# A change to a kernel

A Trainium2 kernel in raw Bass. Each change is traced through the code before it is run; then its result is given, and at the end why.

## The inputs

From the reference program:

~~~python
D_MODEL = 1024
BATCH = 1
SEQ = 512
DEPTH = 2
DEC_BATCH = 8
DEC_SEQ = 8
PAST_LEN = 512
PAGE_SIZE = 128
HEAD_DIM = 64
N_ATTN_HEADS = 8
D_ATTN = N_ATTN_HEADS * HEAD_DIM
D_CONV = D_MODEL - D_ATTN
D_MIX = D_ATTN + D_CONV
D_IN = 3 * D_ATTN + 2 * D_CONV
CONV_WIDTH = 31
CONV_HIST = CONV_WIDTH - 1
DIL_PAIRS = ((128, 1), (512, 4), (2048, 16))
WINDOW_MAX = max(w for w, _ in DIL_PAIRS)
QBLOCK = 128
ROT_DIM = HEAD_DIM // 4
ROPE_THETA = 500000.0
D_FF = -(-8 * D_MODEL // (3 * 256)) * 256
DN_ALPHA = (2 * DEPTH) ** 0.25
DN_BETA = (8 * DEPTH) ** -0.25
LN_EPS = 1e-5
NEG_INF = -1e30
kernel_name = 'hymba_dilated_conformer_decoder_step'
_drawn_inputs = setup_inputs
def setup_inputs(seed: int = 0) -> dict:
    key = jax.random.key(seed)
    ks = jax.random.split(key, 26)
    f32 = jnp.float32
    def nrm(k, shape, scale):
        return jax.random.normal(k, shape, f32) * scale
    buf = min(WINDOW_MAX, PAST_LEN)
    col_scale = jnp.ones((D_IN,), f32).at[2 * D_ATTN:3 * D_ATTN].set(DN_BETA)
    return {
        'x_prompt': nrm(ks[0], (BATCH, SEQ, D_MODEL), 1.0),
        'x_sample': nrm(ks[1], (DEC_BATCH, DEC_SEQ, D_MODEL), 1.0),
        'cache_k': nrm(ks[2], (DEPTH, DEC_BATCH, buf, N_ATTN_HEADS, HEAD_DIM), 1.0),
        'cache_v': nrm(ks[3], (DEPTH, DEC_BATCH, buf, N_ATTN_HEADS, HEAD_DIM), 1.0),
        'state_conv': nrm(ks[4], (DEPTH, DEC_BATCH, CONV_HIST, D_CONV), 0.5),
        'c_prompt': nrm(ks[5], (BATCH, D_MODEL), 1.0),
        'c_sample': nrm(ks[6], (DEC_BATCH, D_MODEL), 1.0),
        'w_in': nrm(ks[7], (DEPTH, D_MODEL, D_IN), D_MODEL ** -0.5) * col_scale,
        'conv_w': nrm(ks[8], (DEPTH, CONV_WIDTH, D_CONV), CONV_WIDTH ** -0.5),
        'conv_b': nrm(ks[9], (DEPTH, D_CONV), 0.02),
        'conv_ln_g': 1.0 + nrm(ks[10], (DEPTH, D_CONV), 0.05),
        'conv_ln_b': nrm(ks[11], (DEPTH, D_CONV), 0.02),
        'beta_attn': 1.0 + nrm(ks[12], (DEPTH, D_ATTN), 0.05),
        'beta_conv': 1.0 + nrm(ks[13], (DEPTH, D_CONV), 0.05),
        'w_out': nrm(ks[14], (DEPTH, D_MIX, D_MODEL), D_MIX ** -0.5 * DN_BETA),
        'ln1_g': 1.0 + nrm(ks[15], (DEPTH, D_MODEL), 0.05),
        'ln1_b': nrm(ks[16], (DEPTH, D_MODEL), 0.02),
        'w_gate': nrm(ks[17], (DEPTH, D_MODEL, D_FF), D_MODEL ** -0.5),
        'w_up': nrm(ks[18], (DEPTH, D_MODEL, D_FF), D_MODEL ** -0.5),
        'w_down': nrm(ks[19], (DEPTH, D_FF, D_MODEL), D_FF ** -0.5 * DN_BETA),
        'ln2_g': 1.0 + nrm(ks[20], (DEPTH, D_MODEL), 0.05),
        'ln2_b': nrm(ks[21], (DEPTH, D_MODEL), 0.02),
        'w_ada': nrm(ks[22], (DEPTH, D_MODEL, 6 * D_MODEL), 0.5 * D_MODEL ** -0.5),
        'b_ada': nrm(ks[23], (DEPTH, 6 * D_MODEL), 0.02),
    }
def setup_inputs(seed=0):
    import zlib
    import numpy as np
    out = dict(_drawn_inputs(seed))
    spreads = {}
    factors = {'conv_b': 8.0, 'conv_ln_g': 8.0, 'conv_ln_b': 31.539, 'beta_attn': 8.0, 'beta_conv': 8.0}
    for name, (base, spread) in spreads.items():
        noise = np.random.default_rng([zlib.crc32(name.encode()), seed]).standard_normal(out[name].shape)
        drawn = base * np.exp(spread * noise) if base else spread * noise
        out[name] = jnp.asarray(drawn.astype(out[name].dtype))
    for name, factor in factors.items():
        out[name] = (out[name] * factor).astype(out[name].dtype)
    return out
~~~

## The kernel

This version passes the check below. Parts that the changes do not touch are left out, as marked.

~~~python
from contextlib import ExitStack
import numpy as np
import concourse.bass as bass
from concourse import mybir
F32 = mybir.dt.float32
F32R = mybir.dt.float32r
ACT = mybir.ActivationFunctionType
ALU = mybir.AluOpType
P = 128
D = 1024
DEPTH = 2
SEQ = 512
NB, NT = 8, 8
# ... lines 14 to 17 left out
KT = D // P
# ... lines 19 to 21 left out
CT = DA // P
FF = 2816
FT = FF // P
CW = 31
HIST = CW - 1
PAST = 512
NVEC = CT * CW + 5 * CT + 4 * KT
EPS = 1e-5
# ... lines 30 to 36 stand in the diff
QB = SEQ // P
UNIT = KT * P
NR, NW = 2, 3
N_IN, N_OUT, N_GU = 2 * CT + 3 * CT, KT, 2 * FT
DN_K = (8, 8, 6)
N_DN = KT * len(DN_K)
OUT0 = N_IN
# ... lines 44 to 46 left out
QKV0 = 2 * CT
Z_IN = 0
Z_OUT = Z_IN + N_IN // 2
# ... lines 50 to 52 left out
PLAIN = 2
FAST = FT - PLAIN
# ... lines 55 to 65 left out
def piece(l, u):
    l, u = l + u // UL, u % UL
    return l * PIECES + (u if u < GP else u - DN0 + GP + Q * FAST)
# ... lines 69 to 87 left out
NG = P // GW
SECTIONS = 6 * DEPTH
QUAD = NG * 512
QUADS = 4 * SECTIONS
FIRST = 8
# ... lines 93 to 116 left out
CENTRED = ((0, 3), (3, 5), (5, 6), (6, 7), (7, 8))
NCEN = len(CENTRED)
TW, TG = 96, 6
PER = dict(h_f=2 * KT, hs_f=2 * KT, h_hi=2 * KT, h_lo=2 * KT, x_hat=2 * KT, ln_done=2 * KT,
           rope_done=2 * CT, vt_ps=2 * CT, vnat_ready=2 * CT, q_zero=1, qz_ready=2 * CT,
           s_ps=2 * QB * CT, s_free=2 * QB * CT, exp_ready=2 * QB * CT, rden_ready=CT, es_ready=2 * QB * CT,
           pt_ps=2 * QB * CT, pt_ready=2 * QB * CT, o_ps=CT, o_free=CT,
           ss_ps=CT, nms_ready=CT, exps_ready=CT, rdens_ready=CT, pts_ps=CT, pts_ready=2 * CT, os_ps=CT, os_ready=CT,
           ost_ps=CT, o_done=2 * CT, hist=16, hist_zero=1,
           conv_done=CT, c_sum=1, c_mean=1, c_cent=CT, c_sq=CT, c_rows=1, c_rows_sb=1, c_var=1, c_sd=1, c_rcol=1, c_spread=1,
# ... lines 127 to 133 stand in the diff
        self.eng, self.sem, self.n = eng, sem, 0
    def of(self, ins):
        ins.then_inc(self.sem, 1)
        self.n += 1
        return self.n
    def wait(self, n):
        if n:
            self.eng.wait_ge(self.sem, n)
    def link(self, ins):
        self.wait(self.of(ins))
    def restart(self):
        if self.n:
            self.wait(self.n)
            self.eng.sem_clear(self.sem)
            self.n = 0
def need(eng, sem, n):
    if n > 0:
        eng.wait_ge(sem, n)
def trunk(nc, xT, cT, ba_d, w_ada, w_mix, w_dn, kc_d, vc_d, st_d, vec_d, rope_d, eye_d, mp_d, msc_d, msn_d,
          y_d, k_d, v_d, cp_d, cs_d):
    with ExitStack() as ctx:
        def sb(name, shape, dt=F32, where=ctx):
            return where.enter_context(nc.sbuf_tensor("sb_" + name, shape, dt))
# ... lines 157 to 162 left out
        z_free = [ctx.enter_context(nc.semaphore(f"z_free{j}")) for j in range(2)]
        x_in = [ctx.enter_context(nc.semaphore(f"x_in{j}")) for j in range(4)]
        big_in = [ctx.enter_context(nc.semaphore(f"big_in{j}")) for j in range(FIRST)]
# ... lines 166 to 168 left out
        def nth(l, name, k):
            return l * PER[name] + k + 1
# ... lines 171 to 194 left out
        ring = sb("ring", [P, 2, QUAD])
        with ExitStack() as a:
            cache_a = sb("cache_a", [P, 2, QUAD], where=a)
            pad = sb("pad", [P, KT // 2 * 2 * T - 2 * QUAD], where=a)
            cache_b = sb("cache_b", [P, 2, QUAD], where=a)
        with ExitStack() as a:
            mean_h = sb("mean_h", [P, T], where=a)
            sq_h = sb("sq_h", [P, KT, T], where=a)
            acc_h = sb("acc_h", [P, T], where=a)
            a_hi = sb("a_hi", [P, FT, T], F32R, where=a)
        h = sb("h", [P, KT, 2, T], F32R)
        h_hi, h_lo = h[:, :, 0, :], h[:, :, 1, :]
        with ExitStack() as a:
            big = sb("big", [P, FIRST, QUAD], where=a)
            c_raw = sb("c_raw", [P, KT, NC_], where=a)
            pick = sb("pick", [P, NC_], where=a)
        with ExitStack() as a:
            qk = sb("qk", [P, 2 * CT, T], where=a)
            vT = sb("vT", [P, CT, T], where=a)
            vnat = sb("vnat", [P, QB + 1, DA], where=a)
            with ExitStack() as b:
# ... lines 216 to 222 stand in the diff
                sg = sb("sg", [P, T], where=b)
            with ExitStack() as b:
# ... lines 225 to 231 left out
            with ExitStack() as b:
                taps = sb("taps", [P, 2, NB // 2, NT, CW], where=b)
            with ExitStack() as b:
                sqm = sb("sqm", [P, CT, T], where=b)
            E = sb("E", [P, 2, E_ALL], where=a)
            with ExitStack() as b:
# ... lines 238 to 243 stand in the diff
                ada_o = sb("ada_o", [P, 512], where=b)
            with ExitStack() as b:
                Os = sb("Os", [P, 2, P], where=b)
            PTs = sb("PTs", [P, QB + 1, P], where=a)
        with ExitStack() as a:
            tt = sb("tt", [P, 4, KT // 2, 2, H], F32R, where=a)
            with ExitStack() as b:
                sb("ahead_hf", [P, FT - KT, T], where=b)
                hf = sb("hf", [P, KT, T], where=b)
            with ExitStack() as b:
                a_lo = sb("a_lo", [P, FT, T], F32R, where=b)
            af = sb("af", [P, FT, T], where=a)
# ... lines 256 to 259 left out
            w_two = sb("w_two", [P, 2, UNIT], where=a)
# ... lines 261 to 267 left out
        SQ, MEAN, ACC = (sq_x, sq_h), (mean_x, mean_h), (acc_x, acc_h)
        ps = ctx.enter_context(nc.psum_tensor("ps", [P, 8, 512], F32))
        A_AT = [(k + FT - 4 * (KT // 2)) % FT for k in range(FT)]
        raws = [w_raw[:, 0], w_raw[:, 1], w_two[:, 0], w_two[:, 1]]
        sel = eye[:].rearrange("p (g c) -> p g c", g=NG)[:, :, 0:NC_]
        Z = [ps[:, 0:2, 0:H], ps[:, 2:4, 0:H]]
        Z_THIRD = ps[:, 4:6, 0:H]
        FIRST_ACC = [ps[:, 6 + j, 0:2 * P] for j in range(2)]
        FIRST_COLS = [ps[:, 6 + j, 2 * P:2 * P + 2 * NC_].rearrange("p (s c) -> p s c", s=2) for j in range(2)]
        first_rows = [ada_o[:, j * 2 * P:(j + 1) * 2 * P] for j in range(2)]
        C_SUM, C_STAT, O_STAT = ps[:, 2:4, 0:H], ps[:, 6:8, 0:H], ps[:, 4:6, 0:H]
        C_COLS, M_COLS = ps[0:TW, 6, H + 32:H + 32 + TG], ps[0:TW, 4, H + 32:H + 32 + 2 * TG]
        MEAN_PS, REST_PS = ps[:, 6:8, 512 - H:512], ps[:, 6:8, 0:H]
        ROWS_PS = RSTD_PS = ps[:, 4:6, 0:H]
        COLS_PS = ps[0:TW, 5, H + 32:H + 32 + 2 * TG]
# ... lines 283 to 285 left out
        def halves(t):
            return t.rearrange("p (h n) -> p h n", h=2)
        def by_seq(t):
            return t.rearrange("p (b t) -> p b t", b=NB)
        def section(l, j):
            return mod[:, MOD_AT[l * 6 + j]]
        def z_taken(l, z0, k):
            return l * ZL + z0 + k + 1
        def quad_at(n):
            if n < FIRST:
                return big[:, n], big_in[n], 16
            seq = (n - FIRST) // 2 if n < 16 else 9 + (n - 16) // 2
            return ring[:, n % 2], r_in[n % 2], 16 * (seq + 1)
        def cache_at(l, what, p):
            if (what, p) in (("k", 2), ("v", 3)):
                return cache_a, ca_in, 16 * (2 * l + (what == "v") + 1)
# ... lines 302 to 304 left out
            return ring, r_in, 16 * (seq + 1)
# ... lines 306 to 320 left out
        def made(eng, l, i):
            if i < PLAIN:
                eng.wait_ge(z_free[1], z_taken(l, Z_GU, i))
            else:
                eng.wait_ge(s["a_f"], fast(l, i) + 1)
# ... lines 326 to 338 left out
        block = ctx.enter_context(nc.Block())
        @block.sync
        def _(sp):
            def fetch(l, u):
                if u < DN0:
                    n, src = UNIT, w_mix[l, u]
                else:
                    m, r = divmod(u - DN0, len(DN_K))
                    n, k0 = DN_K[r] * P, sum(DN_K[:r]) * P
                    src = w_dn[l, m, :, k0:k0 + n]
                need(sp, s["lo_ready"], raw_freed[l, u])
                sp.dma_start(raws[RAW_OF[l, u]][:, 0:n], src).then_inc(w_in[RAW_OF[l, u]], 16)
            def fetch_quad(n):
                dst, sem, _ = quad_at(n)
                if n >= FIRST:
                    need(sp, s["ada_used"], n - 1 if n >= FIRST + 2 else 0)
                sp.dma_start(dst, w_ada[n]).then_inc(sem, 16)
            def fetch_cache(l, what, p):
                buf, sems, _ = cache_at(l, what, p)
                src = (kc_d if what == "k" else vc_d)[l, p]
                for j in range(2):
                    sp.dma_start(buf[:, j], src[:, j]).then_inc(sems[j], 16)
            for dst, src in first_consts:
                sp.dma_start(dst, src).then_inc(s["first_consts"], 16)
            def fetch_x(j):
                part = slice(2 * j, 2 * j + 2)
                sp.dma_start(x[:, part], xT[:, part]).then_inc(x_in[j], 16)
# ... lines 366 to 375 left out
            fetch_x(2)
            fetch_quad(5)
# ... lines 378 to 383 stand in the diff
                if u == 1:
                    need(sp, s["vec_used"], l)
                    sp.dma_start(vec[:], vec_d[l]).then_inc(s["vec_in"], 16)
                if l == 0:
                    for n, at in IN_QUADS.items():
                        if u == (max(3, IN_QUADS[n - 2] + 5) if n - 2 in IN_QUADS else 1):
                            fetch_quad(n)
                    for n in range(GU_QUAD0, QUADS):
# ... lines 392 to 398 stand in the diff
                    sp.wait_ge(z_free[1], z_taken(l, Z_IN, CT - 1))
                    sp.wait_ge(s["hist_zero"], l + 1)
                    sp.dma_start(cp_d[l], uP[:, :, SEQ:SEQ + HIST]).then_inc(s["cv_st"], 16)
                    sp.wait_ge(s["hist"], nth(l, "hist", 15))
                    sp.dma_start(cs_d[l], uS[:, :, :, NT:NT + HIST]).then_inc(s["cv_st"], 16)
                if u == (14 if l == 0 else 5):
                    sp.wait_ge(s["ada_used"], 16 if l == 0 else QUADS)
                    fetch_cache(l, "k", 0)
                if u == QKV0 + 9:
                    sp.wait_ge(s["ss_ps"], nth(l, "ss_ps", 0))
                    fetch_cache(l, "v", 0)
                if u == QKV0 + 12:
                    sp.wait_ge(s["os_ps"], nth(l, "os_ps", 0))
                    fetch_cache(l, "k", 1)
                if u == QKV0 + 15:
                    sp.wait_ge(s["ss_ps"], nth(l, "ss_ps", 1))
                    fetch_cache(l, "v", 1)
                    sp.wait_ge(s["w_used"], piece(l, N_IN))
                    fetch_cache(l, "k", 2)
                    fetch_cache(l, "k", 3)
                if u == QKV0 + 16:
                    sp.wait_ge(s["os_ps"], nth(l, "os_ps", 1))
                    fetch_cache(l, "v", 2)
                    sp.wait_ge(s["ss_ps"], nth(l, "ss_ps", 2))
                    fetch_cache(l, "v", 3)
                if l == 0:
                    for n, (at, _) in OUT_QUADS.items():
                        if u == at + 2:
# ... lines 427 to 438 stand in the diff
                        fetch(l, u)
                    around(l, u)
            for k in range(0, KT, 2):
# ... lines 442 to 449 stand in the diff
                eng.wait_ge(s["first_mod"], 2 * (kt + 1))
                eng.wait_ge(x_in[kt // 2], 16)
            else:
                eng.wait_ge(s["x_hat"], (2 * l + q - 1) * KT + kt + 1)
        @block.gpsimd
        def _(pool):
            st = Steps(pool, s["pool_steps"])
            def modulate(l, q):
                for kt in range(KT):
                    hs, xs = by_seq(hf[:, kt % HF, SEQ:T]), by_seq(x[:, kt, SEQ:T])
                    x_ready(pool, l, q, kt)
                    st.link(nc.gpsimd.tensor_tensor(hs, xs, h_mul[:, kt, 1:].unsqueeze(2).to_broadcast([P, NB, NT]), ALU.mult))
                    nc.gpsimd.tensor_tensor(hs, hs, h_add[:, kt, 1:].unsqueeze(2).to_broadcast([P, NB, NT]), ALU.add)\
                        .then_inc(s["hs_f"], 1)
                st.restart()
            def spread_queries(l, p):
                pool.wait_ge(s["rope_done"], nth(l, "rope_done", 2 * p))
# ... lines 467 to 472 left out
            for l in range(DEPTH):
                modulate(l, 0)
                pool.wait_ge(s["w_used"], piece(l, 0) + 1)
                nc.gpsimd.memset(uP[:, :, 0:HIST], 0.0).then_inc(s["hist_zero"], 1)
# ... lines 477 to 479 left out
                for q, z0 in enumerate((Z_OUT, Z_DN)):
                    for m in range(1, KM):
                        pool.wait_ge(z_free[m % 2], z_taken(l, z0, m // 2))
                        st.wait(st.n)
# ... lines 484 to 489 stand in the diff
        def _(act):
            def split(l, u):
                l, u = l + u // UL, u % UL
                if l >= DEPTH:
                    return
                n = piece(l, u)
                act.wait_ge(w_in[RAW_OF[l, u]], landed_at[l, u])
                need(act, s["w_used"], freed(n, 2))
                nc.scalar.activation(w_hi[:, slot(n):slot(n) + 2, :], w_raw[:, u % 2, :].rearrange("p (h n) -> p h n", h=2), ACT.Copy)\
                    .then_inc(s["hi_ready"], 1)
            def split_quarter(l, i, j):
# ... lines 501 to 507 left out
                nc.scalar.activation(w_hi[:, slot(n)], quarter_source(i, j), ACT.Copy).then_inc(s["hi_ready"], 1)
            def token_sum_high(l, t, ready):
                act.wait_ge(s["t_f"], nth(l, "t_f", ready))
                nc.scalar.activation(tt[:, t, :, 0], part_of(t), ACT.Copy).then_inc(s["t_hi"], 1)
            def multiplied(l, i, j):
                act.wait_ge(s["w_used"], quarter(l, i, j) + 1)
            def a_high(l, k):
# ... lines 515 to 517 left out
                nc.scalar.activation(a_hi[:, A_AT[k]], af[:, k], ACT.Copy).then_inc(s["a_hi"], 1)
            def computed(l, u):
                act.wait_ge(s["w_used"], piece(l, u) + 1)
            def scaled(l, q, kt):
                x_ready(act, l, q, kt)
                nc.scalar.activation(hf[:, kt % HF, 0:SEQ], x[:, kt, 0:SEQ], ACT.Identity, scale=h_mul[:, kt, 0:1],
                                     bias=h_add[:, kt, 0:1]).then_inc(s["h_f"], 1)
            def high(l, q, k):
                act.wait_ge(s["h_f"], nth(l, "h_f", q * KT + k))
                act.wait_ge(s["hs_f"], nth(l, "hs_f", q * KT + k))
                nc.scalar.activation(h_hi[:, k, :], hf[:, k % HF, :], ACT.Copy).then_inc(s["h_hi"], 1)
# ... lines 529 to 537 left out
            def first_modulate():
                for n in range(KT):
                    act.wait_ge(s["ada_used"], n + 1)
                    need(act, s["first_t"], n - 1)
                    nc.scalar.activation(first_rows[n % 2], FIRST_ACC[n % 2], ACT.Copy).then_inc(s["first_sb"], 1)
# ... lines 543 to 549 left out
            def squares(l, q, c):
                act.wait_ge(s["ln_cent"], nth(l, "ln_cent", NCEN * q + c))
                if c >= 3:
                    k = CENTRED[c][0]
                    act.wait_ge(z_free[k % 2], z_taken(l, (Z_OUT, Z_DN)[q], k // 2))
                part = slice(*CENTRED[c])
                nc.scalar.activation(SQ[q][:, part], x[:, part], ACT.Square).then_inc(s["ln_sq"], 1)
            def norm_first(l, q):
                act.wait_ge(s["ln_sum"], nth(l, "ln_sum", 2 * q))
                nc.scalar.activation(halves(MEAN[q][:]), MEAN_PS, ACT.Copy, scale=1.0 / (KM * P)).then_inc(s["ln_mean"], 1)
            def norm_last(l, q):
                squares(l, q, NCEN - 1)
                act.wait_ge(s["ln_rows"], nth(l, "ln_rows", q))
# ... lines 563 to 568 stand in the diff
                act.wait_ge(s["ada_used"], KT * (k + 1))
                need(act, s["ada_t"], k - 1)
                nc.scalar.activation(turn_buffer(k), ps[:, ADA_BANK[k], :], ACT.Copy).then_inc(s["ada_sb"], 1)
            def exps(l, p):
                for i in range(2 * QB):
                    q, e = divmod(i, 2)
# ... lines 575 to 577 left out
                    nc.scalar.activation(blk, blk, ACT.Exp, bias=nm8[p % 2][:, c:c + 1], scale=-1.0,
                                         accum_out=den8[p % 2][:, c:c + 1]).then_inc(s["exp_ready"], 1)
            def shares(l, p, e):
                act.wait_ge(s["rden_ready"], nth(l, "rden_ready", p))
                for q in range(QB):
                    c = q * 2 + e
                    blk = E[:, e, E_OFF[q]:E_OFF[q] + (q + 1) * P]
                    nc.scalar.activation(blk, blk, ACT.Copy, scale=rden8[p % 2][:, c:c + 1]).then_inc(s["es_ready"], 1)
            def turned(l, p, j0, j1):
                need(act, s["o_ps"], l * CT + p)
                for j in range(j0, j1):
# ... lines 589 to 591 left out
                    nc.scalar.activation(PT[:, e, PT_OFF[k]:PT_OFF[k] + n], ps[:, 6 + j % 2, 0:n], ACT.Copy).then_inc(s["pt_ready"], 1)
            def values_by_token(l, p):
                for j, rows in enumerate((P, NS)):
# ... lines 595 to 599 left out
                    else:
                        nc.scalar.activation(vnat[0:rows, QB, cols], ps[0:rows, bank, 0:P], ACT.Copy).then_inc(s["vnat_ready"], 1)
            def outputs(l, p):
                act.wait_ge(s["o_ps"], nth(l, "o_ps", p))
                nc.scalar.activation(oT[:, p, 0:SEQ], ps[:, 7, :], ACT.Copy).then_inc(s["o_free"], 1)
# ... lines 605 to 608 left out
            def sample_turned(l, p):
# ... lines 610 to 614 left out
                nc.scalar.activation(PTs[0:NS, QB, :], ps[0:NS, b1, 0:P], ACT.Copy).then_inc(s["pts_ready"], 1)
# ... lines 616 to 620 left out
            def sample_own(l, p):
                act.wait_ge(s["ost_ps"], nth(l, "ost_ps", p))
                bank, o = OT_AT[p]
                for e in range(2):
                    own = ps[e * HD:(e + 1) * HD, bank, o + e * NT:]
                    own = bass.AP(own.tensor, own.offset, [list(own.ap[0]), [GW, NB // 2], [P + 2 * NT, 2], [1, NT]])
                    nc.scalar.activation(oT[e * HD:(e + 1) * HD, p, SEQ:T].rearrange("p (g b t) -> p g b t", g=NB // 2, b=2), own,
                                         ACT.Copy).then_inc(s["o_done"], 1)
# ... lines 629 to 631 left out
            for l in range(DEPTH):
# ... lines 633 to 637 left out
                for w in range(1, N_IN):
                    computed(l, w - 1)
                    if w - 1 < QKV0:
                        if w % 2:
                            need(act, z_free[1], z_taken(l, Z_IN, (w - 1) // 2 - 1))
                            nc.scalar.activation(halves(sg[:]), Z_THIRD if l == 0 and w == 3 else Z[0], ACT.Sigmoid).then_inc(z_free[0], 1)
# ... lines 644 to 687 left out
                nc.scalar.activation(halves(vT[:, CT - 1]), Z[1], ACT.Copy).then_inc(z_free[1], 1)
# ... lines 689 to 702 left out
                nc.scalar.activation(halves(meanc[:]), C_SUM, ACT.Copy, scale=1.0 / DA).then_inc(s["c_mean"], 1)
# ... lines 704 to 710 left out
                nc.scalar.activation(halves(rowsc[:]), C_STAT, ACT.Copy).then_inc(s["c_rows_sb"], 1)
# ... lines 712 to 715 left out
                nc.scalar.activation(c_sd_col, C_COLS, ACT.Sqrt, scale=1.0 / (GW * DA), bias=eps[0:TW]).then_inc(s["c_sd"], 1)
# ... lines 717 to 737 left out
                nc.scalar.activation(halves(rowso[:]), O_STAT, ACT.Copy).then_inc(s["o_rows_sb"], 1)
                act.wait_ge(s["z_rows"], l + 1)
                nc.scalar.activation(halves(rowsc[:]), C_STAT, ACT.Copy).then_inc(s["z_rows_sb"], 1)
                act.wait_ge(s["m_var"], l + 1)
                nc.scalar.activation(m_sd_col, M_COLS, ACT.Sqrt, scale=1.0 / (GW * DA), bias=eps[0:TW]).then_inc(s["m_sd"], 1)
                for n in range(CT, 2 * CT):
                    act.wait_ge(s["m_f"], nth(l, "m_f", n - CT))
                    nc.scalar.activation(h_hi[:, M_ORDER[n], :], mt[:, n % 2, :], ACT.Copy).then_inc(s["m_hi"], 1)
                act.wait_ge(s["m_spread"], 2 * l + 2)
                nc.scalar.activation(halves(rstdc[:]), C_STAT, ACT.Copy).then_inc(s["rstdc_sb"], 1)
                for m in range(KT - 1):
                    u = OUT0 + m
                    computed(l, u)
                    if l == 0 and u + 1 == 26:
# ... lines 752 to 759 stand in the diff
                            squares(l, 0, c)
                        nc.scalar.preload_act_table(ACT.Sqrt)
# ... lines 762 to 765 left out
                for i in range(PLAIN - 1):
                    u = GU0 + 2 * i
                    computed(l, u)
                    need(act, z_free[1], z_taken(l, Z_GU, i - 1))
                    nc.scalar.activation(halves(gate[:]), Z[0], ACT.Silu).then_inc(z_free[0], 1)
# ... lines 771 to 785 left out
                nc.scalar.activation(halves(gate[:]), Z[0], ACT.Silu).then_inc(z_free[0], 1)
# ... lines 787 to 789 left out
                for i in range(PLAIN, FT):
# ... lines 791 to 793 left out
                    nc.scalar.activation(mid[:], ps[:, 0, 0:H], ACT.Copy).then_inc(s["first_out"], 1)
# ... lines 795 to 807 left out
                    nc.scalar.activation(gate[:, 0:H], ps[:, 0, 0:H], ACT.Silu).then_inc(z_free[0], 1)
# ... lines 809 to 821 left out
                    act.wait_ge(z_free[1], z_taken(l, Z_GU, i))
# ... lines 823 to 845 left out
        def _(dve):
# ... lines 847 to 900 left out
                nc.vector.tensor_tensor(a_lo[:, k], af[:, k], a_hi[:, A_AT[k]].bitcast(F32), ALU.subtract).then_inc(s["a_lo"], 1)
# ... lines 902 to 958 left out
            def mix_residual(m, g):
# ... lines 960 to 969 left out
                nc.vector.tensor_tensor(x[:, m, :], x[:, m, :], dst, ALU.add).then_inc(z_free[u], 1)
            def ffn_residual(m, g):
                u, hs = m % 2, by_seq(gate[:, 0:NS])
                st.wait(st.n)
                if m > KM:
                    dve.wait_ge(s["ln_cent"], nth(l, "ln_cent", NCEN + m - 3))
# ... lines 976 to 981 left out
                nc.vector.tensor_tensor(xs, xs, hs, ALU.add).then_inc(z_free[u], 1)
            def centre(l, q, c):
                part = slice(*CENTRED[c])
                n = part.stop - part.start
                nc.vector.tensor_tensor(x[:, part], x[:, part], MEAN[q][:].unsqueeze(1).to_broadcast([P, n, T]), ALU.subtract)\
                    .then_inc(s["ln_cent"], 1)
            def norm_first(l, q):
                dve.wait_ge(s["ln_mean"], nth(l, "ln_mean", q))
                for j in range(2):
                    dve.wait_ge(z_free[j], z_taken(l, (Z_OUT, Z_DN)[q], (KM - j) // 2))
                for c in range(NCEN):
                    centre(l, q, c)
            def take_rest(l, q, k):
                xk = halves(x[:, k, :])
                st.of(nc.vector.scalar_tensor_tensor(out=xk, in0=REST_PS, scalar=-1.0 / D, in1=xk, op0=ALU.mult, op1=ALU.add))
# ... lines 997 to 1022 stand in the diff
                else:
                    ins = nc.vector.tensor_tensor(xk, xk, RSTD_PS, ALU.mult)
                ins.then_inc(s["x_hat"], 1)
            def ada_bias(sec):
# ... lines 1027 to 1030 left out
                if sec % 6 in (SC1, SC2):
                    ins = nc.vector.scalar_tensor_tensor(out=dst, in0=part, scalar=1.0, in1=bias, op0=ALU.add, op1=ALU.add)
                else:
                    ins = nc.vector.tensor_tensor(dst, part, bias, ALU.add)
                ins.then_inc(s["ada_out"], 1)
            def rotate(l, p, j):
                u = QKV0 + 3 * p + j
                dve.wait_ge(z_free[u % 2], z_taken(l, Z_IN, u // 2))
# ... lines 1039 to 1043 left out
                nc.vector.tensor_tensor(qk[:, j * CT + p, :], zcos[:], zswap[:], ALU.add).then_inc(s["rope_done"], 1)
            def maxima(l, p, between=(0, 0, 0, 0)):
                for q in range(QB):
                    w = (q + 1) * P
                    for e in range(2):
# ... lines 1049 to 1052 left out
                        nc.vector.tensor_tensor_reduce(E[:, e, E_OFF[q]:E_OFF[q] + w], ps[:, 4 + i % 3, 0:w], mp[:, SEQ - w:SEQ],
                                                       -SCALE, MOST, ALU.add, ALU.min, nm8[p % 2][:, i:i + 1]).then_inc(s["s_free"], 1)
# ... lines 1055 to 1094 left out
            for l in range(DEPTH):
# ... lines 1096 to 1101 left out
                sample_step = [0, 0]
                for w in range(1, N_IN):
                    if w % 2 == 0 and w <= QKV0:
# ... lines 1105 to 1111 stand in the diff
                        st.of(nc.vector.tensor_tensor(uP[:, i, HIST:HIST + H], Z[1][:, 0], sg[:, 0:H], ALU.mult))
                        tap_step[i] = st.of(nc.vector.tensor_tensor(uP[:, i, HIST + H:HIST + SEQ], Z[1][:, 1, 0:HP_], sg[:, H:SEQ],
                                                                    ALU.mult))
                        nc.vector.tensor_tensor(uS[:, i, :, HIST:HIST + NT], by_seq(Z[1][:, 1, HP_:H]), by_seq(sg[:, SEQ:T]),
                                                ALU.mult).then_inc(z_free[1], 1)
                    if w > QKV0 and (w - 1 - QKV0) % 3 < 2:
                        rotate(l, *divmod(w - 1 - QKV0, 3))
# ... lines 1119 to 1122 left out
                    p, j = divmod(w - QKV0 - 3, 3)
                    if p >= 0:
# ... lines 1125 to 1130 left out
                                sample_maxima(l, 0)
                            if p == 2:
                                sample_maxima(l, 1)
# ... lines 1134 to 1139 stand in the diff
                maxima(l, 3)
                sample_denominators(l, 1)
                conv_taps(TAPS_TAIL[0], CT)
# ... lines 1143 to 1146 left out
                split(l, N_IN + 2)
# ... lines 1148 to 1158 left out
                for c in range(CT):
                    nc.vector.tensor_tensor(halves(y[:, c, :]), halves(y[:, c, :]), C_STAT, ALU.mult).then_inc(s["c_norm"], 1)
# ... lines 1161 to 1232 left out
                for i in range(PLAIN, FT):
# ... lines 1234 to 1267 left out
                    nc.vector.tensor_tensor(up[:, 0:H], ps[:, 2, 0:H], mid[:], ALU.add).then_inc(s["read_out"], 1)
# ... lines 1269 to 1274 left out
                    nc.vector.tensor_tensor(mid[:], ps[:, 3, 0:H], mid[:], ALU.subtract).then_inc(z_free[1], 1)
# ... lines 1276 to 1281 left out
                    nc.vector.tensor_tensor(af[:, i], up[:], gate[:], ALU.mult).then_inc(s["a_f"], 1)
# ... lines 1283 to 1315 left out
        def _(pe):
            def product(l, u, hi, lo, k0, nk, z, first=True, last=True, hook=None):
                n = piece(l, u)
                pe.wait_ge(s["lo_ready"], n + 1)
# ... lines 1320 to 1337 left out
            def quarter_product(l, i, j):
                n = quarter(l, i, j)
                pe.wait_ge(s["lo_ready"], n + 1)
                for k in range(KT // 2):
                    w = slice(k * P, (k + 1) * P)
                    for t, (a, part) in enumerate(((w_hi, 0), (w_lo, 0), (w_hi, 1))):
                        ins = nc.tensor.matmul(ps[:, FAST_BANK[j], 0:H], a[:, slot(n), w], moving(j, k, part),
                                               start=j < P2 and k == 0 and t == 0, stop=k == KT // 2 - 1 and t == 2,
# ... lines 1346 to 1360 stand in the diff
                            for i in range(2):
                                ins = nc.tensor.matmul(Z[u][:, i], a[:, at, w], b[:, k, i * H:(i + 1) * H],
# ... lines 1363 to 1391 left out
            def rest_sum(l, q, k):
# ... lines 1393 to 1396 left out
                pe.wait_ge(s["ln_cent"], nth(l, "ln_cent", NCEN * q + k - 3))
                pe.wait_ge(z_free[k % 2], z_taken(l, (Z_OUT, Z_DN)[q], k // 2))
# ... lines 1399 to 1401 left out
            def square_rows(l, q, c0, c1):
                for c in range(c0, c1):
                    pe.wait_ge(s["ln_sq"], nth(l, "ln_sq", NCEN * q + c))
# ... lines 1405 to 1413 left out
            def norm_last(l, q):
                rest_sum(l, q, KT - 1)
                pe.wait_ge(s["ln_rows_sb"], nth(l, "ln_rows_sb", q))
                pe.wait_ge(s["ln_sq"], nth(l, "ln_sq", NCEN * (q + 1) - 1))
                for j in range(TG):
                    nc.tensor.matmul(COLS_PS[:, j:j + 1], SQ[q][:, KT - 1, j * TW:(j + 1) * TW], per_d, start=True, stop=True)
                pe.wait_ge(s["ln_rest"], nth(l, "ln_rest", q))
                for j in range(TG):
                    ins = nc.tensor.matmul(COLS_PS[:, TG + j:TG + j + 1], rows[:, j * TW:(j + 1) * TW], row_pick, start=True, stop=True)
                ins.then_inc(s["ln_cols"], 1)
                pe.wait_ge(s["ln_rcol"], nth(l, "ln_rcol", q))
                for i in range(2):
                    spread(RSTD_PS, rstd_col, range(i * TG // 2, (i + 1) * TG // 2)).then_inc(s["ln_rstd"], 1)
            def ada_quad(n):
                k, kt = divmod(n, KT)
                buf, sem, value = quad_at(n)
                pe.wait_ge(sem, value)
# ... lines 1431 to 1435 left out
                ins.then_inc(s["ada_used"], 1)
# ... lines 1437 to 1510 left out
            def sample_scores(l, p):
                b0, b1 = QK_BANKS[p]
                buf, sems, value = cache_at(l, "k", p)
# ... lines 1514 to 1532 left out
            def sample_turn(l, p):
# ... lines 1534 to 1540 left out
                else:
                    pe.wait_ge(z_free[1], z_taken(l, Z_IN, N_IN // 2 - 1))
# ... lines 1543 to 1547 left out
            def sample_outputs(l, p):
                bank = PV_BANK[p]
                buf, sems, value = cache_at(l, "v", p)
                values = values_of(buf)
                for sem in sems:
                    pe.wait_ge(sem, value)
# ... lines 1554 to 1608 left out
                            sample_scores(l, 1)
                        turn_piece(l, p, k)
                return hook
            pe.wait_ge(s["c_ready"], 1)
            pe.wait_ge(s["first_consts"], 16 * len(first_consts))
            def first_columns(n):
                pe.wait_ge(big_in[n], 16)
                need(pe, s["first_mod"], 2 * (n - 1))
                for r in range(2):
                    for g in range(NG):
                        kt = r * NG + g
                        ins = nc.tensor.matmul(FIRST_ACC[n % 2][g * GW:(g + 1) * GW], c_in[:, kt, :],
                                               big[:, n, kt * 2 * P:(kt + 1) * 2 * P], start=r == 0, stop=r == 1)
                ins.then_inc(s["ada_used"], 1)
            def first_turn(n):
                pe.wait_ge(s["first_sb"], n + 1)
                for sec in range(2):
                    ins = nc.tensor.matmul(FIRST_COLS[n % 2][:, sec], first_rows[n % 2][:, sec * P:(sec + 1) * P], pick[:],
                                           start=True, stop=True)
                ins.then_inc(s["first_t"], 1)
            def first_product(u, k):
                if k == 0:
                    pe.wait_ge(s["lo_ready"], u + 1)
# ... lines 1632 to 1634 left out
                at, w = block_of(piece(0, u), k)
# ... lines 1636 to 1654 left out
            for l in range(DEPTH):
# ... lines 1656 to 1659 left out
                for u in range(2 if l else 3, N_IN):
                    pe.wait_ge(z_free[u % 2], z_taken(l, Z_IN, u // 2 - 1))
# ... lines 1662 to 1906 left out
~~~

## The check

Each version is built for the chip and then run in the instruction-level simulator with its race detector on. The run must end, and the outputs must be finite and agree with the reference within bounds. A version can fail by a data race, a semaphore race, a deadlock, NaN or inf, wrong values, a read of memory that it has not written, or a refusal by the build. The simulator fills memory that was never written with NaN and refuses most reads of bytes that still belong to an earlier tile.

## Change 1, to the kernel above

~~~diff
--- before.py
+++ after.py
@@ -30,7 +30,8 @@
 ALPHA = (2 * DEPTH) ** 0.25
 SCALE = HD ** -0.5
 NEG = -1e30
-LAG = 2
+BEHIND = ((), (), (0,), (1,), (2, 3), (4, 5), (6,), (7,))
+BY_POOL = 6
 HF = KT
 MOST = 3.0e38
 M_ORDER = [*range(4, 8), *range(4)]
@@ -127,7 +128,7 @@
            c_norm=CT, cz=CT, z_sq=CT, z_rows=1, z_rows_sb=1, p_sq=1, t_sq=1, o_rows=1, o_rows_sb=1, m_var=1, m_sd=1, m_rcol=1,
            m_spread=2, rstdc_sb=1, m_f=CT, m_hi=2 * CT, m_lo=2 * CT,
            ln_sum=4, ln_mean=2, ln_cent=2 * NCEN, ln_acc=2, ln_sq=2 * NCEN, ln_rows=2, ln_rows_sb=2, ln_rest=2,
-           ln_cols=2, ln_var=2, ln_sd=2, ln_rcol=2, ln_rstd=4, a_f=FAST, a_hi=FT, a_lo=FT,
+           ln_cols=2, ln_var=2, ln_sd=2, ln_rcol=2, ln_rstd=4, ln_rest_sb=2, ln_less=2 * (KT - BY_POOL), a_f=FAST, a_hi=FT, a_lo=FT,
            t_f=4, t_hi=4, t_lo=4, w_sum=3 * FAST, first_out=FAST, read_out=4 * FAST, gate_two=FAST, vec_used=1)
 class Steps:
     def __init__(self, eng, sem):
@@ -216,7 +217,6 @@
                 sqc = sb("sqc", [P, CT, T], where=b)
                 meanc = sb("meanc", [P, T], where=b)
             uP = sb("uP", [P, CT, HIST + SEQ], where=a)
-            uS = sb("uS", [P, CT, NB, HIST + NT], where=a)
             y = sb("y", [P, CT, T], where=a)
             oT = sb("oT", [P, CT, T], where=a)
             with ExitStack() as b:
@@ -238,6 +238,7 @@
                 mt = sb("mt", [P, 2, T], where=b)
                 gm = sb("gm", [P, 2, T], where=b)
             PT = sb("PT", [P, 2, E_ALL], where=a)
+            uS = sb("uS", [P, CT, NB, HIST + NT], where=a)
             Qz = sb("Qz", [P, CT, NB, GW], where=a)
             Es = sb("Es", [P, T + 8], where=a)
             with ExitStack() as b:
@@ -378,6 +379,7 @@
             fetch_quad(6)
             fetch_x(3)
             fetch_quad(7)
+            sp.dma_start(uS[:, :, :, 0:HIST], st_d[0]).then_inc(s["hist"], 16)
             for dst, src in consts:
                 sp.dma_start(dst, src).then_inc(s["consts"], 16)
             def around(l, u):
@@ -392,7 +394,7 @@
                         at = GU0 + 2 * (n - GU_QUAD0) if n < DN_QUAD0 else DN0 + 3 * ((n - DN_QUAD0) // 2) + 2 * ((n - DN_QUAD0) % 2)
                         if u == at + 2:
                             fetch_quad(n)
-                if u == 4:
+                if l and u == 4:
                     sp.wait_ge(s["w_used"], piece(l, 0) + 1)
                     sp.dma_start(uS[:, :, :, 0:HIST], st_d[l]).then_inc(s["hist"], 16)
                 if u == 13:
@@ -427,12 +429,13 @@
                             if n < 18:
                                 sp.wait_ge(s["os_ps"], nth(0, "os_ps", 2))
                             fetch_quad(n)
-                if u == QKV0 + 17:
-                    sp.wait_ge(s["rope_done"], nth(l, "rope_done", 2 * CT - 1))
-                    sp.dma_start(k_d[l], qk[:, CT:2 * CT, :]).then_inc(s["k_st"], 16)
-                    for j in range(2):
-                        sp.wait_ge(z_free[j], z_taken(l, Z_IN, N_IN // 2 - 1))
-                    sp.dma_start(v_d[l], vT[:]).then_inc(s["v_st"], 16)
+                p, j = divmod(u - QKV0 - 7, 3)
+                if 0 <= p < CT and j == 0:
+                    sp.wait_ge(s["rope_done"], nth(l, "rope_done", 2 * p + 1))
+                    sp.dma_start(k_d[l, :, p], qk[:, CT + p, :]).then_inc(s["k_st"], 16)
+                    v = QKV0 + 3 * p + 2
+                    sp.wait_ge(z_free[v % 2], z_taken(l, Z_IN, v // 2))
+                    sp.dma_start(v_d[l, :, p], vT[:, p]).then_inc(s["v_st"], 16)
             for l in range(DEPTH):
                 for u in range(UL):
                     if l or u >= 3:
@@ -442,8 +445,8 @@
                 sp.wait_ge(s["ln_done"], nth(DEPTH, "ln_done", k + 1))
                 sp.dma_start(y_d[:, k:k + 2], x[:, k:k + 2]).then_inc(s["y_st"], 16)
             sp.wait_ge(s["y_st"], 16 * KT // 2)
-            sp.wait_ge(s["k_st"], 16 * DEPTH)
-            sp.wait_ge(s["v_st"], 16 * DEPTH)
+            sp.wait_ge(s["k_st"], 16 * CT * DEPTH)
+            sp.wait_ge(s["v_st"], 16 * CT * DEPTH)
             sp.wait_ge(s["cv_st"], 32 * DEPTH)
         def x_ready(eng, l, q, kt):
             if l == q == 0:
@@ -484,6 +487,10 @@
                         st.of(nc.gpsimd.tensor_tensor(ACC[q][:], (x[:, 0] if m == 1 else ACC[q][:]), x[:, m], ALU.add))
                     st.restart()
                     pool.sem_inc(s["ln_acc"], 1)
+                    pool.wait_ge(s["ln_rest_sb"], nth(l, "ln_rest_sb", q))
+                    pool.wait_ge(s["ln_sq"], nth(l, "ln_sq", NCEN * q + NCEN - 1))
+                    for k in range(BY_POOL, KT):
+                        nc.gpsimd.tensor_tensor(x[:, k], x[:, k], MEAN[q][:], ALU.add).then_inc(s["ln_less"], 1)
                     if q == 0:
                         modulate(l, 1)
         @block.scalar
@@ -563,6 +570,7 @@
                 nc.scalar.activation(halves(rows[0:3 * GW, :]), ROWS_PS[0:3 * GW], ACT.Copy).then_inc(s["ln_rows_sb"], 1)
                 act.wait_ge(s["ln_sum"], nth(l, "ln_sum", 2 * q + 1))
                 nc.scalar.activation(halves(rows[3 * GW:P, :]), REST_PS[3 * GW:P], ACT.Square, scale=1.0 / D).then_inc(s["ln_rest"], 1)
+                nc.scalar.activation(halves(MEAN[q][:]), REST_PS, ACT.Copy, scale=-1.0 / D).then_inc(s["ln_rest_sb"], 1)
                 act.wait_ge(s["ln_var"], nth(l, "ln_var", q))
                 nc.scalar.activation(sd_col, var_col, ACT.Sqrt, bias=eps[0:TW]).then_inc(s["ln_sd"], 1)
             def ada_copy(k):
@@ -752,8 +760,8 @@
                         ada_copy(2)
                     split(l, u + 3)
                     if m == KM:
-                        act.wait_ge(s["k_st"], 16 * (l + 1))
-                        act.wait_ge(s["v_st"], 16 * (l + 1))
+                        act.wait_ge(s["k_st"], 16 * CT * (l + 1))
+                        act.wait_ge(s["v_st"], 16 * CT * (l + 1))
                         norm_first(l, 0)
                     if m == KT - 2:
                         for c in range(NCEN - 1):
@@ -997,26 +1005,26 @@
             def norm_last(l, q):
                 for j in range(2):
                     dve.wait_ge(z_free[j], z_taken(l, (Z_OUT, Z_DN)[q], KT // 2 - 1))
-                dve.wait_ge(s["ln_rest"], nth(l, "ln_rest", q))
-                for k in range(2):
-                    take_rest(l, q, k)
+                dve.wait_ge(s["ln_rest_sb"], nth(l, "ln_rest_sb", q))
+                take_rest(l, q, 0)
                 dve.wait_ge(s["ln_cols"], nth(l, "ln_cols", q))
                 nc.vector.tensor_reduce(var_col, COLS_PS.rearrange("p (c j) -> p j c", c=2), mybir.AxisListType.X, ALU.add)\
                     .then_inc(s["ln_var"], 1)
                 dve.wait_ge(s["ln_sd"], nth(l, "ln_sd", q))
                 nc.vector.reciprocal(rstd_col, sd_col).then_inc(s["ln_rcol"], 1)
-                for k in range(2, 4):
+                for k in range(1, 3):
                     take_rest(l, q, k)
             def normalise(l, q, k):
-                if k >= 4:
-                    if k == KT - 1:
-                        dve.wait_ge(s["ln_sq"], nth(l, "ln_sq", NCEN * q + NCEN - 1))
+                if k in (4, 5):
                     take_rest(l, q, k)
+                if k >= BY_POOL:
+                    dve.wait_ge(s["ln_less"], nth(l, "ln_less", (KT - BY_POOL) * q + k - BY_POOL))
                 st.wait(st.n)
                 xk = halves(x[:, k, :])
                 if k == 0:
                     dve.wait_ge(s["ln_rstd"], nth(l, "ln_rstd", 2 * q))
                     st.of(nc.vector.tensor_tensor(xk[:, 0], xk[:, 0], RSTD_PS[:, 0], ALU.mult))
+                    take_rest(l, q, 3)
                     dve.wait_ge(s["ln_rstd"], nth(l, "ln_rstd", 2 * q + 1))
                     ins = nc.vector.tensor_tensor(xk[:, 1], xk[:, 1], RSTD_PS[:, 1], ALU.mult)
                     st.wait(st.n)
@@ -1105,7 +1113,6 @@
                         i = w // 2 - 1
                         if w == 2:
                             dve.wait_ge(s["vec_in"], 16 * (l + 1))
-                            dve.wait_ge(s["hist"], nth(l, "hist", 15))
                             dve.wait_ge(s["hist_zero"], l + 1)
                         computed(l, w - 1)
                         dve.wait_ge(z_free[0], z_taken(l, Z_IN, i))
@@ -1134,6 +1141,7 @@
                         if (p, j) == (1, 0):
                             sample_denominators(l, 0)
                     if w % 2 == 0 and w <= QKV0:
+                        dve.wait_ge(s["hist"], nth(l, "hist", 15))
                         dve.wait_ge(z_free[1], z_taken(l, Z_IN, w // 2 - 1))
                         conv_sample(l, w // 2 - 1)
                     conv_taps(TAPS[l][w], min(w // 2, CT))
@@ -1346,15 +1354,11 @@
                                                skip_group_check=j >= P2)
                 ins.then_inc(s["w_used"], 1)
             def products_by_tile(l, u0, order, parts_ready):
-                for step in range(KT + LAG):
-                    if step in (0, LAG):
-                        pe.wait_ge(s["lo_ready"], piece(l, u0 + step // LAG) + 1)
-                    if step < KT:
-                        parts_ready(step)
-                    for u in range(2):
-                        n = step - u * LAG
-                        if not 0 <= n < KT:
-                            continue
+                for step in range(KT):
+                    parts_ready(step)
+                    for u, n in ((0, step), *((1, n) for n in BEHIND[step])):
+                        if n == 0:
+                            pe.wait_ge(s["lo_ready"], piece(l, u0 + u) + 1)
                         k = order[n]
                         at, w = block_of(piece(l, u0 + u), k)
                         for t, (a, b) in enumerate(((w_hi, h_hi), (w_lo, h_hi), (w_hi, h_lo))):
~~~

### Trace

1. Hunks in order.
 - `BEHIND` and `BY_POOL = 6` replace `LAG`.
 - `PER` gains `ln_rest_sb=2` and `ln_less=2 * (KT - BY_POOL)`, which is 4.
 - `uS` moves from between `uP` and `y` to between `PT` and `Qz`.
 - The layer-0 history DMA into `uS` moves to the start; the `u == 4` DMA is kept for layer 1 only.
 - The k and v stores are split per pair; the final counts become `16 * CT * DEPTH`.
 - Pool adds `MEAN[q]` to `x[:, 6]` and `x[:, 7]`, incrementing `ln_less`.
 - ACT writes `MEAN[q]` from `REST_PS`, incrementing `ln_rest_sb`.
 - ACT's `k_st`/`v_st` waits are scaled by `CT`.
 - DVE `norm_last`/`normalise` reorder `take_rest`.
 - DVE's `hist` wait moves to just before `conv_sample`.
 - `products_by_tile` follows `BEHIND`.

2. `BEHIND`. Steps 0 to 7 give u=0 tiles 0..7. The u=1 tiles are none, none, 0, 1, (2,3), (4,5), 6, 7, so each appears once and in order. `lo_ready` is awaited at n=0 for each u: at step 0 for u=0 and at step 2 for u=1, the same steps as before. Whether a left-out line still names `LAG` cannot be seen.

3. `ln_rest_sb`. Can ACT overwrite `MEAN[q]` while DVE still centres with it? ACT has waited for `ln_sum` 2q+1, which follows the rest sums. `rest_sum` for k=7 has `pe.wait_ge(s["ln_cent"], nth(l, "ln_cent", NCEN * q + k - 3))`, index 4, the last centring chunk. The write is therefore behind every centring read. `REST_PS` is read by ACT, and DVE's `take_rest` starts only after `ln_rest_sb`, so banks 6 and 7 do not have two readers there.

4. Pool's adds. The operands `x` and `MEAN` are SBUF, which Pool may access. Pool waits for `ln_rest_sb` and the last `ln_sq`, so ACT's squares of x 6 and 7 are done, and PE's sums over x preceded `ln_sum`. The values are x + (-rest/D), the same as `take_rest`. DVE waits for `ln_less` at 2q+k-6 plus one before scaling blocks 6 and 7: for l=0, q=0 that is 1 and 2, and for q=1 it is 3 and 4. DVE's own blocks are 0, then 1 and 2, then 3, then 4 and 5, so all eight blocks are covered once. No cycle shows: Pool needs ACT's write, ACT needs PE, and none of them needs `ln_less`.

5. Stores. `divmod(u - QKV0 - 7, 3)` fires at u = 15, 18, 21 and 24 with p = 0..3. At u=15 it waits for `rope_done` index 1 (piece 9) and for piece 10's `z_free[0]`, both earlier pieces than the fetch position. Four DMAs share `k_st`, but the printed waits ask for the full 64 per layer, so no partial count is trusted. This holds.

6. The early `uS` load. Is its new address clear of early users? T=576, and the sizes in bytes per partition are: `qk` 18432, `vT` 9216, `vnat` 10240, `uP` 4·542·4 = 8672, `y` 9216, `oT` 9216. The sum is 64992. `E` and `PT` (1280 columns per half, if E_ALL is the triangular sum) add 20480, giving `uS` at 85472 plus whatever lines 225-231 keep. `big` with `c_raw` and `pick` ends at 65860, well below.
 `hf` ends at 36864 + 32256 + 18432 = 87552, which would touch `uS` by 2080 bytes if the left-out lines keep nothing. However, `sg` and `taps` are used at the same time by ACT and DVE in the passing code, so at least one persistent buffer of about `sg`'s 2304 bytes must lie between them, moving `uS` to 87776 or more. This place stays undecided on unseen lines and is not counted as a fault.

7. The `hist` wait. DVE's writes go to `uS[:, :, :, HIST:HIST + NT]` and the DMA's to `0:HIST`, which are disjoint. `conv_sample` comes after the moved wait. The `cs_d` store also waits for `hist`. This order is sound.

8. What did the old `uS` shelter? The scope `with ExitStack() as b:` holding `sqc` and `meanc` closes just before `uP`, so both alias whatever is allocated next.
 - `sqc` is 4·576·4 = 9216 and `meanc` is 2304, so they occupy offsets 0 to 11520 from the start of `uP`.
 - Before: `uP` 8672 plus `uS` 4·8·38·4 = 4864 makes 13536, so both buffers fit over dead convolution inputs and `y` began beyond them.
 - After: `y` begins at offset 8672. `sqc[:, 3]` (6912..9216) covers the first 544 bytes of `y[:, 0]`. `meanc` (9216..11520) covers `y[:, 0]` (8672..10976) from byte 544 on, and the first 544 bytes of `y[:, 1]` (10976..13280).

9. Is `y` live then? `nc.scalar.activation(halves(meanc[:]), C_SUM, ACT.Copy, scale=1.0 / DA)` runs after the channel sums, and `y` is still needed: `tensor_tensor(halves(y[:, c, :]), halves(y[:, c, :]), C_STAT, ALU.mult)` reads every block later. So ACT overwrites convolution results with the mean, in both layers, on every schedule. The wrong data reaches the conv half of the mix.

10. Does it also break an order? The centring between `c_mean` and `c_cent=CT` stands in left-out lines; its names and counts suggest four DVE subtracts of `meanc` from `y[:, c]`. Centring c=0 would write bytes of `meanc` that c=1 reads, and c=1 would write bytes that c=2 reads. These were independent instructions before, so a wait between them had no purpose. The Trainium skill's VectorE page says that the DRAIN does not make a same-engine read-after-write safe. The kernel itself links dependent DVE steps through `st`. Each subtract also has an output that partially overlaps its second input. Without a wait, the detector meets an unordered pair while the run is still going, before outputs are compared. If the hidden loop does wait, only wrong finite values remain.

11. Weighing. The `uS` move uncovers `y` beneath `sqc` and `meanc`; the corruption is certain from the printed allocations. The forecast is that the detector meets the centring on DVE first, as a data race, with wrong values second. The LayerNorm split, the stores and `BEHIND` hold up.

Verdict before the run: it fails with a data race (chance of passing: 5 in 100).

### Result

The version read memory that it had not written, or went out of bounds.

~~~text
RuntimeError: Attempt to read data for sbuf tensor sb_y (id: 43) accessed memory that's potentially conflicting with
  - sb_meanc (line 157, 
~~~

## Trying a fix

Step 8 of the trace found this fault: a read of `sb_y` reaches bytes that `sb_meanc` now shares. The cut message confirms that pair, but as a refused read rather than the forecast race. The repair must keep `sqc` and `meanc` (11520 bytes) clear of `y`.

~~~diff
--- before.py
+++ after.py
@@ -218,4 +218,5 @@
                 meanc = sb("meanc", [P, T], where=b)
             uP = sb("uP", [P, CT, HIST + SEQ], where=a)
+            sb("under_meanc", [P, CT, NB, HIST + NT], where=a)
             y = sb("y", [P, CT, T], where=a)
             oT = sb("oT", [P, CT, T], where=a)
@@ -239,5 +240,4 @@
                 gm = sb("gm", [P, 2, T], where=b)
             PT = sb("PT", [P, 2, E_ALL], where=a)
-            uS = sb("uS", [P, CT, NB, HIST + NT], where=a)
             Qz = sb("Qz", [P, CT, NB, GW], where=a)
             Es = sb("Es", [P, T + 8], where=a)
@@ -247,4 +247,5 @@
                 Os = sb("Os", [P, 2, P], where=b)
             PTs = sb("PTs", [P, QB + 1, P], where=a)
+            uS = sb("uS", [P, CT, NB, HIST + NT], where=a)
         with ExitStack() as a:
             tt = sb("tt", [P, 4, KT // 2, 2, H], F32R, where=a)
~~~

The 4864-byte spacer puts `y` through `PTs` back at their passing addresses, and `meanc` ends 2016 bytes below `y`. `uS` behind `PTs` stays beyond `big`, `hf` and `ada_o`, so the early load remains possible. The region grows by 4864 bytes. The main risk is a left-out buffer or a missing wait between the `cs_d` store and a later writer of these bytes. Chance of passing: 77 in 100.

The patched version was refused by the build.

~~~text
AssertionError: ran out of SBUF while allocating tensor sb_uS (dt.float32[128, 4, 8, 38]); need 4864B, have 32B (base=229312, top=229344)
  line 1900, in kernel: trunk(nc, **args)
  line 249, in trunk: uS = sb("uS", [P, CT, NB, HIST + NT], where=a)
  line 157, in sb: return where.enter_context(nc.sbuf_tensor("sb_" + name, shape, dt))
~~~

### A second try, on top of the first

The first cause stands, but its patch fell short: `sb_uS` needs 4864 bytes and 32 remain. The spacer kept the old total and `uS` was added to it, so the region cannot grow. `sqc` and `meanc` need 9216 + 2304 = 11520 bytes over dead buffers. `uP` and `uS` together supply 8672 + 4864 = 13536, as before the change; `uP` alone is 2848 short. The cure is to move the scope and `uP` along with `uS`, between `PT` and `Qz`, and drop the spacer. The total is then the passing one, and `uS` and everything behind it keep the addresses of change 1. Putting `uS` back beside `uP` at the old place would lay the early history load over `big`. The other printed scopes there fit: `sqm` under `E`, `mt` with `gm` under `PT`.

~~~diff
--- before.py
+++ after.py
@@ -214,9 +214,4 @@
             vT = sb("vT", [P, CT, T], where=a)
             vnat = sb("vnat", [P, QB + 1, DA], where=a)
-            with ExitStack() as b:
-                sqc = sb("sqc", [P, CT, T], where=b)
-                meanc = sb("meanc", [P, T], where=b)
-            uP = sb("uP", [P, CT, HIST + SEQ], where=a)
-            sb("under_meanc", [P, CT, NB, HIST + NT], where=a)
             y = sb("y", [P, CT, T], where=a)
             oT = sb("oT", [P, CT, T], where=a)
@@ -240,4 +235,9 @@
                 gm = sb("gm", [P, 2, T], where=b)
             PT = sb("PT", [P, 2, E_ALL], where=a)
+            with ExitStack() as b:
+                sqc = sb("sqc", [P, CT, T], where=b)
+                meanc = sb("meanc", [P, T], where=b)
+            uP = sb("uP", [P, CT, HIST + SEQ], where=a)
+            uS = sb("uS", [P, CT, NB, HIST + NT], where=a)
             Qz = sb("Qz", [P, CT, NB, GW], where=a)
             Es = sb("Es", [P, T + 8], where=a)
@@ -247,5 +247,4 @@
                 Os = sb("Os", [P, 2, P], where=b)
             PTs = sb("PTs", [P, QB + 1, P], where=a)
-            uS = sb("uS", [P, CT, NB, HIST + NT], where=a)
         with ExitStack() as a:
             tt = sb("tt", [P, 4, KT // 2, 2, H], F32R, where=a)
~~~

Nothing grows, and `meanc` again ends inside `uS`, 2016 bytes before its end. The existing waits that protect the `cp_d` and `cs_d` reads from the statistics writes likely still serve. `uP` now lies partly over `hf`, but its writes follow the first product, which needs all of `h`. `y` through `PT` move 8672 bytes lower than in change 1, over consumed parts of `big`. The risk is a left-out buffer or wait tied to the old addresses. Chance of passing: 80 in 100.

The patched version passed the check.

The pass bears out the relocation: `sqc` and `meanc` again cover only `uP` and `uS`, total space is unchanged, and the early load stays. The patch cures the fault, adds no order and gives up no part of the change. It was not run on a chip. The first patch guessed at room that printed lines do not show. The second try's statement that `uP` lies partly over `hf` is true. The refusal puts the end of `PTs` at 229312, and `af` ends 87552 bytes into the same region. The printed buffers up to `PTs`, spacer included, take 99328 bytes with E_ALL at 1280, and the left-out lines before `E` keep 9216 more. That puts `uP` at 86016, partly over the end of `hf` at 87552. By the same count `E` and `PT` lie beyond `big`, and not over its consumed parts. That E_ALL is 1280, and with it that `sqm` fits under `E`, rests on left-out lines.

## Why change 1 failed

The deciding rule is the check's own: the simulator refuses most reads of bytes that still belong to an earlier tile, whether or not waits order the accesses. The instruction refused is not shown; likely it is the first centring read of `y`, which is left out. Before the change, `uS` behind `uP` kept `y` beyond the closed scope.

A chip would be harmed too (not run): the code puts the mean over convolution results that are still live.

The trace in hindsight. Steps 8 and 9 reached the cause with the right bytes. The faults are in steps 10 and 11.

Step 10 says "Without a wait, the detector meets an unordered pair while the run is still going". That rests on the absence of a wait in centring lines that are not printed. Its sentence "Each subtract also has an output that partially overlaps its second input" is false for blocks 2 and 3: `y[:, 2]` begins at 13280, beyond the end of `meanc` at 11520, so only blocks 0 and 1 overlap it. Its sentence "If the hidden loop does wait, only wrong finite values remain" is false too, since the refused read remains. Step 11 then made this possible race the forecast, with "wrong values second".

Neither step applied the printed statement that the simulator "refuses most reads of bytes that still belong to an earlier tile". Step 9 had already given an ordered case: ACT writes `meanc`, and `y` is read afterwards. The certain fault was therefore the ownership read, ahead of either alternative.

The possible race on the centring and the wrong values come from the same overlap. The patched version has neither, since `y` now ends before the scope that holds `sqc` and `meanc`.

To carry over. When a buffer is moved out from after a closed inner scope, add up again which later buffers the scoped ones now cover. If a covered buffer is still live, expect this checker to refuse its read even where waits order the accesses.
